# A change to a kernel

A Trainium2 kernel in raw Bass. Each change is traced through the code before it is run; then its result is given, and at the end why.

## The inputs

From the reference program:

~~~python
D_MODEL = 1024
BATCH = 1
SEQ = 128
DEPTH = 1
DEC_BATCH = 1
DEC_SEQ = 512
PAST_LEN = 128
GRID_W = 64
Q_BLOCK = 128
ROPE_THETA = 10000.0
LN_EPS = 1e-5
A_HEADS = 8
A_HEAD_DIM = 64
A_V_DIM = 2 * A_HEAD_DIM
B_HEADS = 16
B_KV_HEADS = 4
B_HEAD_DIM = 64
A_QK_W = A_HEADS * 2 * A_HEAD_DIM
A_V_W = A_HEADS * A_V_DIM
B_Q_W = B_HEADS * B_HEAD_DIM
B_KV_W = B_KV_HEADS * B_HEAD_DIM
IN_SPLITS = (A_QK_W, A_QK_W, A_V_W, B_Q_W, B_KV_W, B_KV_W, D_MODEL, D_MODEL)
IN_W = sum(IN_SPLITS)
IN_OFFSETS = [sum(IN_SPLITS[:i + 1]) for i in range(len(IN_SPLITS) - 1)]
N_GROUPS = 4
EXPERTS_PER_GROUP = 4
N_EXPERTS = N_GROUPS * EXPERTS_PER_GROUP
TOP_K_FINE = 2
EXPERT_FF = 512
DEEPNORM_ALPHA = (2 * DEPTH) ** 0.25
DEEPNORM_BETA = (8 * DEPTH) ** -0.25
kernel_name = "hybrid_diffattn_gqa_hiermoe_prefix_ctx_step"
~~~

The reference program's inputs, by name, type and shape:

~~~text
x_prompt: float32 [1, 128, 1024]
x_sample: float32 [1, 512, 1024]
cache_a_k: float32 [1, 1, 128, 8, 2, 64]
cache_a_v: float32 [1, 1, 128, 8, 128]
cache_b_k: float32 [1, 1, 128, 4, 64]
cache_b_v: float32 [1, 1, 128, 4, 64]
c: float32 [1, 1024]
c_ctx: float32 [1024]
w_ada: float32 [1, 1024, 6144]
b_ada: float32 [1, 6144]
w_in: float32 [1, 1024, 6656]
lambda_q1: float32 [1, 64]
lambda_k1: float32 [1, 64]
lambda_q2: float32 [1, 64]
lambda_k2: float32 [1, 64]
a_subln_g: float32 [1, 128]
b_q_g: float32 [1, 64]
b_k_g: float32 [1, 64]
w_br_a: float32 [1, 1024, 1024]
w_br_b: float32 [1, 1024, 1024]
w_o: float32 [1, 1024, 1024]
ln1_g: float32 [1, 1024]
ln1_b: float32 [1, 1024]
w_coarse: float32 [1, 1024, 4]
b_coarse: float32 [1, 4]
w_fine: float32 [1, 1024, 16]
b_fine: float32 [1, 16]
w_gate_up: float32 [1, 16, 1024, 1024]
w_down: float32 [1, 16, 512, 1024]
ln2_g: float32 [1, 1024]
ln2_b: float32 [1, 1024]
~~~

## The kernel

This version passes the check below. Parts that the changes do not touch are left out, as marked.

~~~python
import math
from contextlib import ExitStack
import numpy as np
import concourse.bass as bass
from concourse import mybir
F32 = mybir.dt.float32
F32R = mybir.dt.float32r
I32 = mybir.dt.int32
U32 = mybir.dt.uint32
ACT = mybir.ActivationFunctionType
ALU = mybir.AluOpType
AX = mybir.AxisListType
P = 128
D = 1024
KD = D // P
N_LAT = 512
N_CTX = 128
TL = N_LAT // P
NT = TL + 1
PROMPT = TL
GRID_W = 64
# ... lines 22 to 26 left out
NE = 16
NG = 4
# ... lines 29 to 31 left out
EPS = 1e-5
# ... lines 33 to 35 left out
CW = 512
NC_CH = 4
N_ADA = 6 * D // CW
# ... lines 39 to 43 left out
MAPS_A = 2 * A_HEADS
# ... lines 45 to 53 left out
def rsqrt(dve, link, y, v, half, shifted):
    link(dve.tensor_scalar(shifted, v.bitcast(I32), 1, None, ALU.logical_shift_right))
    link(dve.tensor_scalar(y.bitcast(I32), shifted, -1.0, float(RSQRT_MAGIC), ALU.mult, ALU.add))
    for _ in range(3):
        link(dve.tensor_tensor(half, y, y, ALU.mult))
        link(dve.scalar_tensor_tensor(half, half, -0.5, v, ALU.mult, ALU.mult))
        link(dve.scalar_tensor_tensor(y, half, 1.5, y, ALU.add, ALU.mult))
def rsqrt_column(dve, link, y, v, t, shifted):
    link(dve.tensor_scalar(shifted, v.bitcast(I32), 1, None, ALU.logical_shift_right))
    link(dve.tensor_scalar(y.bitcast(I32), shifted, -1.0, float(ROOT_MAGIC), ALU.mult, ALU.add))
    for a in ROOT_SCALES:
        link(dve.scalar_tensor_tensor(t, y, v, y, ALU.mult, ALU.mult))
        link(dve.scalar_tensor_tensor(y, t, 3 * a * a, y, ALU.subtract, ALU.mult))
def chain(eng, sem):
    count = [0]
    def link(ins):
        count[0] += 1
        ins.then_inc(sem, 1)
        eng.wait_ge(sem, count[0])
    return link
def over(ap, n, shape):
    return ap.unsqueeze(n).to_broadcast(shape)
def hybrid_step(nc, t):
    with ExitStack() as ctx:
        def sb(name, shape, dt=F32, stack=ctx):
            return stack.enter_context(nc.sbuf_tensor(name, shape, dt))
        def sem(name):
            return ctx.enter_context(nc.semaphore(name))
# ... lines 82 to 89 left out
        mod_scr = dram("modulation", (2, 6 * D))
        o_scr = dram("attention_out", (NT, P, D))
        ot_scr = dram("attention_turned", (KD, P, NT * P))
        x1_scr = dram("x_after_ln1", (NT, P, D))
        h2_scr = dram("h2_rows", (NT * P, D))
        pair_scr = dram("pair_rows", (2 * NT * P, D))
        ident = sb("identity", [P, P])
        pick_cols = sb("pick_cols", [P, 2])
        pick_rows = sb("pick_rows", [N_ADA, N_ADA, 2])
# ... lines 99 to 105 stand in the diff
        w_raw = sb("w_raw", [P, NC_CH, 2, CW])
        w_parts = [sb("w_parts0", [P, 2, NC_CH, 2, CW], F32R)]
# ... lines 108 to 113 left out
        lo_done = sem("w_lo_done")
# ... lines 115 to 119 left out
        pj_ready = sem("proj_ready")
        pj_free = [sem(f"proj_free{i}") for i in range(4)]
        tr_ready = sem("turned_ready")
        tr_free = [sem(f"turned_free{i}") for i in range(2)]
# ... lines 124 to 130 left out
        NB = len(blocks)
# ... lines 132 to 142 left out
        units = []
# ... lines 144 to 150 left out
        units = [("ada", -1, ci, 0) for ci in range(4)] + units
        N_EARLY = 4
        pj_no, n = {}, 0
# ... lines 154 to 157 left out
        N_PJ = n
# ... lines 159 to 168 stand in the diff
        N_TR = n
        def key_col(tt):
            return {PROMPT: NKEY, NT: N_LAT}.get(tt, tt * P)
        def bank(n):
            return pair[(n % 4) // 2][:, (n % 2) * CW:(n % 2 + 1) * CW]
        def turned(n):
            return pair[2 + n % 2]
        def first_of_block(i):
            return units[i][1] not in (None, -1) and not any(u[1] == units[i][1] for u in units[:i])
# ... lines 178 to 185 left out
        for i, (kind, b, ci, tt) in enumerate(units):
# ... lines 187 to 205 left out
        for i, (kind, b, ci, tt) in enumerate(units):
# ... lines 207 to 226 left out
        ada_early_in = [[sem(f"ada_early_in{i}_{c}") for c in range(NC_CH)] for i in range(2)]
# ... lines 228 to 234 stand in the diff
        h_done = sem("h_split")
# ... lines 236 to 251 left out
        h_hi = sb("h_hi", [P, KD, NT * P], F32R, s12)
        h_lo = sb("h_lo", [P, KD, NT * P], F32R, s12)
        mod_parts = sb("mod_parts", [P, 2, CW], F32, s12)
        cond_cols = sb("cond_columns", [P, KD, 32], F32, s12)
        bias12 = sb("ada_bias", [N_ADA, CW], F32, s12)
# ... lines 257 to 270 left out
        h_mod = sb("h_modulated", [P, KD, NT * P], F32, s1)
# ... lines 272 to 292 left out
        PR, RR, BLOCKS, GROUP, OST = 4, 16, 40, 4, 4
# ... lines 294 to 372 left out
        s4 = ExitStack()
# ... lines 374 to 380 left out
        rows = sb("rows", [P, NT, D], F32, s4)
        logit = sb("logits", [P, NT, NG + NE], F32, s4)
# ... lines 383 to 388 left out
        table = sb("words_of_slot", [P, TCOLS, 4], U32, s4)
        row_now = sb("rows_wanted", [P, 1], U32, s4)
# ... lines 391 to 401 stand in the diff
        s4a = ExitStack()
# ... lines 403 to 412 left out
        osh = sb("o_shift", [P, 8], I32, s4a)
# ... lines 414 to 426 stand in the diff
        yc = sb("second_expert_rows", [P, NT, D], F32, s7)
        zs = sb("z_sums", [P, NT], F32, s7)
        zm = sb("z_minus_mean", [P, NT], F32, s7)
# ... lines 430 to 437 stand in the diff
        oh_g = sb("group_pick", [P, NT, NG], F32, s5)
        ex = sb("exp_args", [P, NT, NG + 1], F32, s5)
# ... lines 440 to 473 left out
        yo = sb("expert_out_rows", [P, D], F32, s6)
        x1_c = sb("x1_rows_c", [P, D], F32, s6)
        s6.close()
        exp_in = sem("route_exp_in")
        exp_out = sem("route_exp_out")
        ones_done = sem("ones_done")
# ... lines 480 to 508 left out
        z_done = sem("z_done")
        zq_done = sem("z_squares_done")
        zr_done = sem("z_rstd_done")
        zn_done = sem("z_normed")
        zg_done = sem("z_scaled")
# ... lines 514 to 523 stand in the diff
        def landing(place, c):
            return ((w_raw, raw_in, NB), (raw_b, raw_b_in, 0), (raw_c, raw_c_in, 0))[place][0][:, c]
        def landed(place, turn, c):
            done, earlier = ((raw_in, NB), (raw_b_in, 0), (raw_c_in, 0))[place]
# ... lines 528 to 558 left out
        mg_done = sem("merge_steps")
# ... lines 560 to 565 stand in the diff
        x4_in = [sem(f"x_rows_in{i}") for i in range(2)]
        ya_done = sem("y_normed")
# ... lines 568 to 579 stand in the diff
        for b in range(4):
            last_no[B_WA + b] = N_PJ + NT * (b + 1) - 1
        last_no[NB - 2], last_no[NB - 1] = tail_no["wo", NT - 1, 0], tail_no["wo", NT - 1, 1]
        TR_O, TR_M, TR_H = N_TR, N_TR + NT, N_TR + 2 * NT
# ... lines 584 to 588 left out
        def _(sp):
# ... lines 590 to 596 left out
            def ada_weights(ci):
                if ci >= 2 and ci != 4:
                    sp.wait_ge(pj_ready, pj_no[ada_unit[ci - 2 if ci < 4 else ci - 1]] + 1)
                for c in range(NC_CH):
                    dst, done, _ = ada_place(ci, c)
                    sp.dma_start(dst, ada_chunk(ci, c)).then_inc(done, 16)
            for tt in range(NT):
                src = t["x_prompt"][0] if tt == PROMPT else t["x_sample"][0, tt * P:(tt + 1) * P]
# ... lines 605 to 608 left out
            for i, name in enumerate(("lambda_q1", "lambda_k1", "lambda_q2", "lambda_k2")):
                sp.dma_start(lam_in[:, i], t[name][0:1, :].to_broadcast([P, HD])).then_inc(lam_in_s, 16)
# ... lines 611 to 613 left out
            sp.dma_start(g_q[:], t["b_q_g"][0:1, :].to_broadcast([P, HD])).then_inc(cache_in, 16)
# ... lines 615 to 622 stand in the diff
                if b - 2 < N_ADA - 4:
                    ada_weights(b + 2)
                weights(b)
            sp.wait_ge(pj_ready, N_PJ)
# ... lines 627 to 657 left out
            sp.wait_ge(pj_ready, last_no[NB - 1] + 1)
            for c in range(NC_CH):
                sp.dma_start(raw_b[:, c], expert_chunk(0, 1, c)).then_inc(raw_b_in[c], 16)
            for c in range(NC_CH):
                sp.dma_start(raw_c[:, c], expert_chunk(1, 0, c)).then_inc(raw_c_in[c], 16)
            sp.wait_ge(tr_ready, N_TR2)
            sp.wait_ge(h2_st, 16 * NT)
            sp.wait_ge(x1_st[0], 16 * 3)
            sp.wait_ge(x1_st[1], 16 * 2)
            for tt in range(NT):
                sp.dma_start(xq[tt], x1_scr[tt]).then_inc(x_in[tt], 16)
            def expert_in(block, tile, r):
                q, place, _ = block
                e = sp.value_load(ctl[0:1, bass.ds(1 + tile, 1)], min_val=0, max_val=NE - 1)
                for c in range(NC_CH):
                    sp.wait_ge(lo_done, NC_CH * (NB + q - 3) + c + 1)
# ... lines 674 to 684 left out
            sp.wait_ge(moe_over, 1)
# ... lines 686 to 696 stand in the diff
                for c in range(NC_CH):
                    act.wait_ge(raw_in[c], 16 * (b + 1))
                    if b >= 2:
                        act.wait_ge(pj_ready, last_no[b - 2] + 1)
# ... lines 701 to 703 left out
            def after(i):
                kind = units[i][0]
                for j, n in zip(tst_no.get(i, []), tr_no[i]):
# ... lines 707 to 710 left out
                    act.activation(tst[:, j % TST, 0:nm, 0], turned(n)[:, 0:nm * P].rearrange("p (m q) -> p m q", q=P), ACT.Copy,
                                   scale=head_scale(kind)).then_inc(turned_hi, 1)
            def post(i):
# ... lines 714 to 731 left out
                if kind in ("bq", "bkv"):
# ... lines 733 to 738 left out
                    act.activation(sq[:, k % 2, 0:w], bank(n)[:, 0:w], ACT.Square).then_inc(sq_done, 1)
            act.wait_ge(const_in, 48)
# ... lines 741 to 759 stand in the diff
                                   bias=mod_t[:, k, 0:1], scale=mod_t[:, KD + k, 0:1]).then_inc(hm_done, 1)
            for i in range(N_EARLY, len(units)):
# ... lines 762 to 911 left out
            round_hidden(middle + 1)
# ... lines 913 to 933 stand in the diff
            def split_lo(b):
                for c in range(NC_CH):
                    dve.wait_ge(hi_done, NC_CH * b + c + 1)
                    dve.tensor_tensor(w_parts[b % 2][:, 1, c], w_raw[:, c], w_parts[b % 2][:, 0, c].bitcast(F32),
                                      ALU.subtract).then_inc(lo_done, 1)
# ... lines 939 to 1006 left out
            def after(i):
                kind, b, ci, tt = units[i]
                if i in tst_no:
                    n, j, nm = tr_no[i][0], tst_no[i][0], head_pairs(kind)
                    dve.wait_ge(turned_hi, j + 1)
                    dve.scalar_tensor_tensor(tst[:, j % TST, 0:nm, 1],
                                             turned(n)[:, 0:nm * P].rearrange("p (m q) -> p m q", q=P), head_scale(kind),
                                             tst[:, j % TST, 0:nm, 0].bitcast(F32), ALU.mult,
                                             ALU.subtract).then_inc(tr_free[n % 2], 1)
                if kind != "ada":
                    return
# ... lines 1018 to 1028 stand in the diff
                    m = ms_no[i]
                    if m >= 2:
                        dve.wait_ge(ms_st[m % 2], 16 * (m // 2))
                    dve.tensor_copy(mst[:, m % 2], turned(n)[0:2, 0:CW]).then_inc(tr_free[n % 2], 1)
# ... lines 1033 to 1041 left out
            for tt in range(NT):
# ... lines 1043 to 1045 left out
                link(last)
# ... lines 1047 to 1063 stand in the diff
                dve.wait_ge(hi_done, c + 1)
                dve.tensor_tensor(w_parts[0][:, 1, c], w_raw[:, c], w_parts[0][:, 0, c].bitcast(F32),
                                  ALU.subtract).then_inc(lo_done, 1)
                for k in (2 * c, 2 * c + 1):
                    dve.wait_ge(hm_done, k + 1)
# ... lines 1069 to 1079 stand in the diff
            after(len(units) - 1)
# ... lines 1081 to 1181 left out
            rest_merged(NT - 1)
# ... lines 1183 to 1201 stand in the diff
                    c = slice(h * CW, (h + 1) * CW)
                    dve.tensor_tensor(y[:, c], bank(n), bc[:, cnd, 0, c], ALU.mult).then_inc(pj_free[n % 4], 1)
                    dve.wait_ge(pj_free[n % 4], n // 4 + 1)
                    if h == 0:
                        dve.wait_ge(x4_in[tt % 2], 16 * (tt // 2 + 1))
                    link(dve.scalar_tensor_tensor(y[:, c], xr[:, tt % 2, c], ALPHA, y[:, c], ALU.mult, ALU.add))
# ... lines 1208 to 1244 stand in the diff
            def pick_max(dst, src, top):
                link(dve.tensor_reduce(top, src, AX.X, ALU.max))
# ... lines 1247 to 1295 left out
            link(dve.tensor_scalar(place_i[:, 0], slot_i[:], P - 1, None, ALU.bitwise_and))
            link(dve.tensor_scalar(place_i[:, 1], slot_i[:], 7, None, ALU.logical_shift_right))
            link(dve.tensor_copy(place[:], place_i[:]))
            tiles = tab[:, T_TILE:T_TILE + TILES]
            for i in range(2):
                link(dve.tensor_tensor(tile_words[:, i, :, 2], over(tiles, 1, [P, NT, TILES]),
                                       over(place[:, 1, :, i], 2, [P, NT, TILES]), ALU.is_equal))
                for w in range(3):
# ... lines 1304 to 1368 left out
            def combine(tt):
                cnd = 0 if tt == PROMPT else 1
                y = ya[:, tt]
                dve.wait_ge(y_in[tt], 32)
                link(dve.tensor_tensor(y, y, yc[:, tt], ALU.add))
                link(dve.tensor_tensor(y, y, g2[:, cnd], ALU.mult))
# ... lines 1375 to 1412 stand in the diff
                if n >= 4:
                    pe.wait_ge(pj_free[n % 4], n // 4)
# ... lines 1415 to 1417 left out
            def project(i):
# ... lines 1419 to 1423 left out
                if kind == "ada":
                    for kk in range(KD):
                        if kk % 2 == 0:
                            src, done, value = ada_place(ci, kk // 2)
                            pe.wait_ge(done, value)
                        g = kk % 4
                        last = pe.matmul(bank(n)[32 * g:32 * g + 32], cond_cols[:, kk], src[:, kk % 2],
                                         start=kk < 4, stop=kk >= 4)
# ... lines 1432 to 1459 stand in the diff
                    n = tr_no[i][0]
                    wait_turned(n)
# ... lines 1462 to 1469 stand in the diff
                        last = pe.matmul(out, pick_rows[:, ci], bias12[:], start=False, stop=True)
                    last.then_inc(tr_ready, 1)
                    return
                if i not in tst_no:
                    return
                if kind in ("ck", "cbk"):
                    pe.wait_ge(cache_in, 112)
                    src = cache[:, D:] if kind == "cbk" else cache[:, ci * CW:(ci + 1) * CW]
                elif i in rows_no:
                    pe.wait_ge(rows_done, rows_no[i])
                else:
                    pe.wait_ge(pj_free[pj_no[i] % 4], pj_no[i] // 4 + 1)
                if i in rr_no:
                    src = rr[:, rr_no[i] % 2]
                elif i in pst_no:
                    src = pst[:, pst_no[i] % 2]
                n = tr_no[i][0]
                wait_turned(n)
                for m in range(head_pairs(kind)):
                    last = pe.transpose(turned(n)[:, m * P:(m + 1) * P], src[:, m * P:(m + 1) * P], ident[:])
                last.then_inc(tr_ready, 1)
# ... lines 1491 to 1504 stand in the diff
                wait_turned(n)
# ... lines 1506 to 1523 stand in the diff
                pe.wait_ge(pj_free[i], (N_PJ + 3 - i) // 4)
            for i in range(2):
                pe.wait_ge(tr_free[i], (N_TR + 1 - i) // 2)
# ... lines 1527 to 1578 left out
            def turn_rows(n, src):
                wait_turned(n)
                for k in range(KD):
                    last = pe.transpose(turned(n)[:, k * P:(k + 1) * P], src[:, k * P:(k + 1) * P], ident[:])
                last.then_inc(tr_ready, 1)
# ... lines 1584 to 1599 left out
            for v in range(4 * NT):
# ... lines 1601 to 1609 left out
                cols = slice(tt * P, (tt + 1) * P)
                three_passes(bank(n), ot_hi[br][:, :, cols], ot_lo[br][:, :, cols], b, KD).then_inc(pj_ready, 1)
                if v == 0:
                    turn_o(1)
# ... lines 1614 to 1619 stand in the diff
                        n = tail_no["wo", tt, h]
                        b = NB - 2 + h
                        wait_bank(n)
                        pe.wait_ge(lo_done, NC_CH * (b + 1))
# ... lines 1624 to 1639 stand in the diff
            pe.wait_ge(tab_in, 32)
            for i in range(4):
                pe.wait_ge(pj_free[i], (N_PJ2 + 3 - i) // 4)
# ... lines 1643 to 1714 left out
        def _(pool):
# ... lines 1716 to 1829 left out
            pool.wait_ge(pj_ready, N_PJ + 4 * NT)
            for i in range(2):
                pool.dma_start(ln1[:, i], t["ln1_b" if i else "ln1_g"][0:1, :].to_broadcast([P, D])).then_inc(s4b_in, 16)
# ... lines 1833 to 1843 stand in the diff
            pool.wait_ge(h2_st, 16 * NT)
            pool.wait_ge(tr_ready, N_TR2)
            pool.dma_start(ln2_g, t["ln2_g"][0:1, :].to_broadcast([P, D])).then_inc(s7_in, 16)
            for c in range(2):
                pool.dma_start(g2[:, c], mod_scr[c:c + 1, 5 * D:6 * D].to_broadcast([P, D])).then_inc(s7_in, 16)
# ... lines 1849 to 1879 left out
            pool.wait_ge(y_free, middle + 1 + OFF)
# ... lines 1881 to 1890 stand in the diff
                pool.wait_ge(ms_st[s], 16 * (N_MS // 2))
# ... lines 1892 to 1898 left out
def shape_constants():
# ... lines 1900 to 1902 left out
    rows = np.repeat(np.arange(N_LAT // GRID_W, dtype=f), GRID_W)
    cols = np.tile(np.arange(GRID_W, dtype=f), N_LAT // GRID_W)
# ... lines 1905 to 1935 left out
~~~

## The check

Each version is built for the chip and then run in the instruction-level simulator with its race detector on. The run must end, and the outputs must be finite and agree with the reference within bounds. A version can fail by a data race, a semaphore race, a deadlock, NaN or inf, wrong values, a read of memory that it has not written, or a refusal by the build. The simulator fills memory that was never written with NaN and refuses most reads of bytes that still belong to an earlier tile.

## Change 1, to the kernel above

~~~diff
--- before.py
+++ after.py
@@ -99,7 +99,6 @@
         cond = sb("cond", [P, KD, 2])
         cond_t = sb("cond_tanh", [P, KD, 2])
         mod_t = sb("mod_transposed", [P, 2 * KD, 2])
-        mod_b = sb("mod_bias_turned", [P, 2 * KD, 2])
         lam_s = sb("lambda_sums", [P, 2])
         lam_e = sb("lambda_exps", [P, 2])
         nlam = sb("minus_lambda", [P, 1])
@@ -159,10 +158,10 @@
         last_no = {units[i][1]: pj_no[i] for i in sorted(pj_no)}
         GROUPS = {"q": 1, "k": 1, "bq": 1, "bkv": 1, "ck": 1, "cbk": 1, "ada": 1, "v": 0, "g": 0}
         tr_no, n = {}, 0
-        TR_BIAS, H_GROUP0 = 0, 1
-        for i in range(N_EARLY):
-            tr_no[i] = [H_GROUP0 + KD + i]
-        n = H_GROUP0 + KD + N_EARLY
+        tr_no[0], tr_no[1] = [0], [1]
+        H_GROUP0 = 2
+        tr_no[2], tr_no[3] = [H_GROUP0 + KD], [H_GROUP0 + KD + 1]
+        n = N_EARLY + KD
         for i in range(N_EARLY, len(units)):
             tr_no[i] = list(range(n, n + GROUPS[units[i][0]]))
             n += GROUPS[units[i][0]]
@@ -228,7 +227,6 @@
         ada_in = [sem(f"ada_in{c}") for c in range(NC_CH)]
         pick_done = sem("picks_built")
         mod_done = sem("mod_columns_done")
-        mod_b_done = sem("mod_bias_done")
         hm_done = sem("h_modulated_done")
         cond_silu = sem("cond_silu")
         norm_done = sem("x_normed")
@@ -391,11 +389,9 @@
         out_now = sb("rows_written", [P, 4], U32, s4)
         ctl = sb("control", [P, 1 + TILES], I32, s4)
         st4 = sb("row_stats", [P, 12], F32, s4)
-        mv4 = sb("row_mean_var", [P, 2], F32, s4)
-        va4 = sb("row_var", [P, 1], F32, s4)
-        rs4 = sb("row_rstd", [P, 1], F32, s4)
-        hf4 = sb("row_root_step", [P, 1], F32, s4)
-        sh4 = sb("row_shift", [P, 1], I32, s4)
+        va4 = sb("row_var", [P, 2], F32, s4)
+        hf4 = sb("row_root_step", [P, 2], F32, s4)
+        sh4 = sb("row_shift", [P, 2], I32, s4)
         before = sb("earlier_tokens", [P, P], F32, s4)
         ones = sb("ones", [P, P], F32, s4)
         tab = sb("tables", [P, TAB_W], F32, s4)
@@ -414,13 +410,20 @@
         gcol = sb("subln_gain", [P, 1], F32, s4a)
         s4a.close()
         s4b = ExitStack()
-        yb = sb("y_rows", [P, 2, D], F32, s4b)
+        YR = 3
+        yb = sb("y_rows", [P, YR, D], F32, s4b)
         xr = sb("x_rows", [P, 2, D], F32, s4b)
         ln1 = sb("ln1_gain_bias", [P, 2, D], F32, s4b)
         bc = sb("mod_rows", [P, 2, 3, D], F32, s4b)
         h2t = sb("h2_turned", [P, KD, P], F32, s4b)
         w_rt = sb("router_weights", [P, KD, NG + NE], F32, s4b)
         b_rt = sb("router_bias", [P, NG + NE], F32, s4b)
+        NR = NG + NE
+        mod_c = sb("shift2_scale2_rows", [4 * KD, P], F32, s4b)
+        w_rm = sb("router_weights_modulated", [P, KD, 4, NR], F32, s4b)
+        l_row = sb("logit_rows", [P, 4, NR], F32, s4b)
+        row_mv = sb("rows_mean_var", [P, NT + 1, 2, 2], F32, s4b)
+        row_r = sb("rows_rstd", [P, NT + 1, 2], F32, s4b)
         s4b.close()
         s7 = ExitStack()
         ya = sb("first_expert_rows", [P, NT, D], F32, s7)
@@ -430,8 +433,9 @@
         zq = sb("z_squares", [P, NT], F32, s7)
         zv = sb("z_var", [P, NT], F32, s7)
         zr = sb("z_rstd", [P, NT], F32, s7)
-        zt = sb("z_root_step", [P, 2], F32, s7)
-        zi = sb("z_root_bits", [P, 2], I32, s7)
+        zn = sb("z_shift", [P, NT], F32, s7)
+        zt = sb("z_root_step", [P, 1], F32, s7)
+        zi = sb("z_root_bits", [P, 1], I32, s7)
         s7.close()
         s5 = ExitStack()
         mc = sb("coarse_max", [P, NT], F32, s5)
@@ -514,10 +518,7 @@
         out_cleared = sem("out_set_to_bias")
         out_st = sem("out_stored")
         moe_over = sem("moe_over")
-        lnb_in = sem("ln2_bias_in")
-        zn_finished = sem("z_prompt_finished")
-        prompt_st = sem("prompt_out_stored")
-        ln2_g, g2, ln2_b = rows[:, 0], rows[:, 1:3], yo[:]
+        ln2_g, g2 = rows[:, 0], rows[:, 1:3]
         xq = [rows[:, 3], rows[:, 4], x1_b[:, 0], x1_b[:, 1], x1_c[:]]
         w_gu = t["w_gate_up"][0].rearrange("e (k p) n -> p e k n", p=P)
         w_dn = t["w_down"][0].rearrange("e (k p) n -> p e k n", p=P)
@@ -560,6 +561,7 @@
         mh_done = sem("merged_hi_done")
         mt_done = sem("merged_split")
         s4b_in = sem("ln1_router_in")
+        S4B_IN = 8 * 16
         tab_in = sem("tables_in")
         gate1_in = sem("gate1_in")
         mod_in = sem("shift2_scale2_in")
@@ -568,12 +570,17 @@
         x1_done = sem("x1_done")
         x1_st = [sem(f"x1_stored{i}") for i in range(2)]
         h2_done = sem("h2_done")
+        h2_last = sem("h2_last_done")
+        r2_done = sem("last_root_done")
         h2t_done = sem("h2_turned_done")
-        tail_no, n = {}, N_PJ + 4 * NT
+        tail_no, n = {"columns": N_PJ + 4 * NT}, N_PJ + 4 * NT + 1
         for tt in range(NT + 2):
             if tt < NT:
                 tail_no["wo", tt, 0], tail_no["wo", tt, 1] = n, n + 1
                 n += 2
+            if tt == 1:
+                tail_no["rows"] = n
+                n += 1
             if tt >= 2:
                 tail_no["L", tt - 2] = n
                 n += 1
@@ -615,8 +622,8 @@
             sp.dma_start(g_k[:], t["b_k_g"][0:1, :].to_broadcast([P, HD])).then_inc(cache_in, 16)
             sp.dma_start(cache[:, 0:D], t["cache_a_k"][0, 0].rearrange("s h n d -> s (h n d)")).then_inc(cache_in, 16)
             sp.dma_start(cache[:, D:], t["cache_b_k"][0, 0].rearrange("s h d -> s (h d)")).then_inc(cache_in, 16)
-            for tt in range(TL):
-                dst = t["y_sample"][0, tt * P:(tt + 1) * P]
+            for tt in range(NT):
+                dst = t["y_prompt"][0] if tt == PROMPT else t["y_sample"][0, tt * P:(tt + 1) * P]
                 sp.dma_start(dst, t["ln2_b"][0:1, :].to_broadcast([P, D])).then_inc(out_cleared, 16)
             weights(1)
             for b in range(2, NB - 4):
@@ -686,11 +693,7 @@
             for tt in range(NT):
                 sp.dma_start(ya[:, tt], pair_scr[tt * P:(tt + 1) * P]).then_inc(y_in[tt], 16)
                 sp.dma_start(yc[:, tt], pair_scr[(NT + tt) * P:(NT + tt + 1) * P]).then_inc(y_in[tt], 16)
-            sp.dma_start(ln2_b, t["ln2_b"][0:1, :].to_broadcast([P, D])).then_inc(lnb_in, 16)
-            sp.wait_ge(zn_finished, 1)
-            sp.dma_start(t["y_prompt"][0], ya[:, PROMPT]).then_inc(prompt_st, 16)
-            sp.wait_ge(out_st, 16 * TL)
-            sp.wait_ge(prompt_st, 16)
+            sp.wait_ge(out_st, 16 * NT)
         @block.scalar
         def _(act):
             def split_hi(b):
@@ -741,19 +744,18 @@
             act.activation(cond_t[:], cond[:], ACT.Tanh, scale=0.5).then_inc(cond_silu, 1)
             post(0)
             post(1)
-            for k in range(0, KD, 2):
+            for k in range(KD):
                 n = H_GROUP0 + k
                 act.wait_ge(tr_ready, n + 1)
                 act.copy(h_mod[:, k], turned(n)[:, 0:NT * P]).then_inc(tr_free[n % 2], 1)
             post(2)
             post(3)
+            act.wait_ge(mod_done, 4)
             for c in range(NC_CH):
                 act.wait_ge(raw_in[c], 16)
                 act.copy(w_parts[0][:, 0, c], w_raw[:, c]).then_inc(hi_done, 1)
-                if c == 0:
-                    act.wait_ge(mod_done, 4)
                 for k in (2 * c, 2 * c + 1):
-                    act.wait_ge(tr_free[(H_GROUP0 + k) % 2], (H_GROUP0 + k) // 2 + 1)
+                    act.wait_ge(tr_free[k % 2], (H_GROUP0 + k) // 2 + 1)
                     act.activation(h_mod[:, k, 0:N_LAT], h_mod[:, k, 0:N_LAT], ACT.Identity,
                                    bias=mod_t[:, k, 1:2], scale=mod_t[:, KD + k, 1:2])
                     act.activation(h_mod[:, k, N_LAT:], h_mod[:, k, N_LAT:], ACT.Identity,
@@ -913,21 +915,17 @@
             take_out(middle + 1, last_block(middle + 1)[0])
             def square_z(tt):
                 act.wait_ge(z_done, tt + 1)
-                act.activation(xq[tt], ya[:, tt], ACT.Square, bias=zm[:, tt:tt + 1],
+                act.activation(yc[:, tt], ya[:, tt], ACT.Square, bias=zm[:, tt:tt + 1],
                                accum_out=zq[:, tt:tt + 1]).then_inc(zq_done, 1)
             def norm_z(tt):
-                act.wait_ge(zr_done, tt // 2 + 1)
-                act.wait_ge(zg_done, tt + 1)
-                act.activation(ya[:, tt], yc[:, tt], ACT.Copy, scale=zr[:, tt:tt + 1]).then_inc(zn_done, 1)
-            square_z(0)
-            square_z(1)
-            norm_z(0)
-            norm_z(1)
-            square_z(2)
-            square_z(3)
-            norm_z(2)
-            norm_z(3)
-            square_z(4)
+                act.wait_ge(zr_done, tt + 1)
+                act.activation(yc[:, tt], ya[:, tt], ACT.Identity, bias=zn[:, tt:tt + 1],
+                               scale=zr[:, tt:tt + 1]).then_inc(zn_done, 1)
+            for tt in range(NT + 1):
+                if tt < NT:
+                    square_z(tt)
+                if tt:
+                    norm_z(tt - 1)
         @block.vector
         def _(dve):
             link = chain(dve, dve_link)
@@ -1018,11 +1016,11 @@
                 n = tr_no[i][0]
                 dve.wait_ge(tr_ready, n + 1)
                 if ci < 4:
-                    if ci == 0:
-                        dve.wait_ge(mod_b_done, 1)
-                        dve.wait_ge(tr_free[TR_BIAS % 2], 1)
-                    dst, bias = [m[:, 4 * ci:4 * ci + 4].rearrange("p k c -> p (k c)") for m in (mod_t, mod_b)]
-                    dve.tensor_tensor(dst, turned(n)[:, 0:8], bias, ALU.add).then_inc(tr_free[n % 2], 1)
+                    dst = mod_t[:, 4 * ci:4 * ci + 4].rearrange("p k c -> p (k c)")
+                    if ci < 2:
+                        dve.tensor_copy(dst, turned(n)[:, 0:8]).then_inc(tr_free[n % 2], 1)
+                    else:
+                        dve.tensor_scalar(dst, turned(n)[:, 0:8], 1.0, None, ALU.add).then_inc(tr_free[n % 2], 1)
                     dve.wait_ge(tr_free[n % 2], n // 2 + 1)
                     dve.nop().then_inc(mod_done, 1)
                 else:
@@ -1047,17 +1045,9 @@
                 link(dve.bn_aggr(mv[:, tt], stats[:, tt]))
             link(dve.tensor_scalar(var5[:], mv[:, :, 1], EPS, None, ALU.add))
             rsqrt(dve, link, rstd5[:], var5[:], half5[:], shift5[:])
-            dve.wait_ge(tr_ready, TR_BIAS + 1)
-            b4 = turned(TR_BIAS)[:, 0:4 * KD].rearrange("p (k c) -> p k c", c=2)
-            dve.tensor_copy(mod_b[:, 0:KD], b4[:, 0:KD]).then_inc(mod_b_done, 1)
-            dve.tensor_scalar(mod_b[:, KD:], b4[:, KD:], 1.0, None, ALU.add).then_inc(tr_free[TR_BIAS % 2], 1)
             for tt in range(NT):
                 dve.tensor_scalar(x5[:, tt], x5[:, tt], mv[:, tt, 0:1], rstd5[:, tt:tt + 1],
                                   ALU.subtract, ALU.mult).then_inc(norm_done, 1)
-            for k in range(1, KD, 2):
-                n = H_GROUP0 + k
-                dve.wait_ge(tr_ready, n + 1)
-                dve.tensor_copy(h_mod[:, k], turned(n)[:, 0:NT * P]).then_inc(tr_free[n % 2], 1)
             for i in range(N_EARLY):
                 after(i)
             for c in range(NC_CH):
@@ -1069,11 +1059,9 @@
                     link(dve.tensor_copy(h_hi[:, k], h_mod[:, k]))
                     dve.tensor_tensor(h_lo[:, k], h_mod[:, k], h_hi[:, k].bitcast(F32), ALU.subtract).then_inc(h_done, 1)
             for i in range(N_EARLY, len(units)):
-                if first_of_block(i) and i > N_EARLY:
+                if first_of_block(i):
                     split_lo(units[i][1] + 1)
                 post(i)
-                if i == N_EARLY + 1:
-                    split_lo(1)
                 if i - 2 >= N_EARLY:
                     after(i - 2)
             after(len(units) - 2)
@@ -1183,19 +1171,24 @@
             split_lo(NB - 1)
             def row_stats(src, h):
                 return dve.bn_stats(st4[:, 6 * h:6 * h + 6], src[:, h * CW:(h + 1) * CW])
-            def row_norm(src, dst, factor, shift, done):
-                link(dve.bn_aggr(mv4[:], st4[:]))
-                link(dve.tensor_scalar(va4[:], mv4[:, 1:2], EPS, None, ALU.add))
-                rsqrt_column(dve, link, rs4[:], va4[:], hf4[:], sh4[:])
-                link(dve.scalar_tensor_tensor(dst, src, mv4[:, 0:1], factor, ALU.subtract, ALU.mult))
+            def roots(j, c):
+                w = c.stop - c.start
+                link(dve.tensor_scalar(va4[:, 0:w], row_mv[:, j, c, 1], EPS, None, ALU.add))
+                if w == 1:
+                    rsqrt_column(dve, link, row_r[:, j, c], va4[:, 0:1], hf4[:, 0:1], sh4[:, 0:1])
+                else:
+                    rsqrt(dve, link, row_r[:, j, c], va4[:], hf4[:], sh4[:])
+            def norm_row(src, dst, j, layer, factor, shift, done):
+                link(dve.scalar_tensor_tensor(dst, src, row_mv[:, j, layer, 0:1], factor, ALU.subtract, ALU.mult))
                 sm, val = done
-                dve.scalar_tensor_tensor(dst, dst, rs4[:], shift, ALU.mult, ALU.add).then_inc(sm, 1)
+                dve.scalar_tensor_tensor(dst, dst, row_r[:, j, layer:layer + 1], shift, ALU.mult, ALU.add).then_inc(sm, 1)
                 dve.wait_ge(sm, val)
-            def first_norm(tt):
+            def first_sum(tt):
                 cnd = 0 if tt == PROMPT else 1
-                y = yb[:, tt % 2]
-                if tt >= 2:
-                    dve.wait_ge(x1_st[tt % 2], 16 * (tt // 2))
+                y = yb[:, tt % YR]
+                if tt >= YR:
+                    dve.wait_ge(x1_st[(tt - YR) % 2], 16 * ((tt - YR) // 2 + 1))
+                    dve.wait_ge(tr_ready, TR_H + tt - YR + 1)
                 for h in range(2):
                     n = tail_no["wo", tt, h]
                     dve.wait_ge(pj_ready, n + 1)
@@ -1208,37 +1201,71 @@
                     last = row_stats(y, h)
                 last.then_inc(ya_done, 1)
                 dve.wait_ge(ya_done, tt + 1)
-                dve.wait_ge(s4b_in, 6 * 16)
-                row_norm(y, y, ln1[:, 0], ln1[:, 1], (x1_done, tt + 1))
+                link(dve.bn_aggr(row_mv[:, tt, 1], st4[:]))
+            def first_norm(tt):
+                norm_row(yb[:, tt % YR], yb[:, tt % YR], tt, 1, ln1[:, 0], ln1[:, 1], (x1_done, tt + 1))
+            def second_sum(tt):
+                row_stats(yb[:, tt % YR], 0)
+                link(row_stats(yb[:, tt % YR], 1))
+                link(dve.bn_aggr(row_mv[:, tt + 1, 0], st4[:]))
             def second_norm(tt):
                 cnd = 0 if tt == PROMPT else 1
-                y = yb[:, tt % 2]
-                row_stats(y, 0)
-                link(row_stats(y, 1))
-                row_norm(y, rows[:, tt], bc[:, cnd, 2], bc[:, cnd, 1], (h2_done, tt + 1))
+                norm_row(yb[:, tt % YR], rows[:, tt], tt + 1, 0, bc[:, cnd, 2], bc[:, cnd, 1], (h2_done, tt + 1))
+            def modulate_router():
+                n = tail_no["columns"]
+                dve.wait_ge(pj_ready, n + 1)
+                cols = bank(n)[:, 0:4 * KD].rearrange("p (c m k) -> p k c m", c=2, m=2)
+                for i in range(4):
+                    last = dve.scalar_tensor_tensor(w_rm[:, :, i], over(cols[:, :, i % 2, 1 - i // 2], 2, [P, KD, NR]), 0.0 if i >= 2 else 1.0,
+                                                    w_rt[:], ALU.add, ALU.mult)
+                last.then_inc(pj_free[n % 4], 1)
+            def take_rows():
+                n = tail_no["rows"]
+                dve.wait_ge(pj_ready, n + 1)
+                both = bank(n)[:, 0:4 * NR].rearrange("p (i e) -> p i e", e=NR)
+                link(dve.tensor_scalar(l_row[:, 0:2], both[:, 0:2], -1.0, None, ALU.mult))
+                dve.tensor_tensor(l_row[:, 2:4], both[:, 2:4], over(b_rt[:], 1, [P, 2, NR]), ALU.add).then_inc(pj_free[n % 4], 1)
+                dve.wait_ge(pj_free[n % 4], n // 4 + 1)
             def take_logits(tt):
+                cnd = 0 if tt == PROMPT else 1
                 n = tail_no["L", tt]
                 dve.wait_ge(pj_ready, n + 1)
-                dve.wait_ge(s4b_in, 6 * 16)
-                dve.tensor_tensor(logit[:, tt], bank(n)[:, 0:NG + NE], b_rt[:], ALU.add).then_inc(pj_free[n % 4], 1)
+                dve.scalar_tensor_tensor(logit[:, tt], l_row[:, cnd], row_mv[:, tt + 1, 0, 0:1], bank(n)[:, 0:NR],
+                                         ALU.mult, ALU.add).then_inc(pj_free[n % 4], 1)
                 dve.wait_ge(pj_free[n % 4], n // 4 + 1)
+                link(dve.scalar_tensor_tensor(logit[:, tt], logit[:, tt], row_r[:, tt + 1, 0:1], l_row[:, 2 + cnd],
+                                              ALU.mult, ALU.add))
             dve.wait_ge(words_set, 4)
             link(dve.tensor_scalar(words[:, :, :, 0:2], words[:, :, :, 0:2].bitcast(U32), -1.0, float(NOBODY), ALU.mult, ALU.add))
             link(dve.tensor_copy(places[:], places[:].bitcast(U32)))
+            dve.memset(ones[:], 1.0).then_inc(ones_done, 1)
             dve.wait_ge(gate1_in, 32)
-            for tt in range(NT):
+            dve.wait_ge(s4b_in, S4B_IN)
+            modulate_router()
+            first_sum(0)
+            roots(0, slice(1, 2))
+            first_norm(0)
+            dve.wait_ge(mod_in, 64)
+            link(dve.tensor_scalar(bc[:, :, 2], bc[:, :, 2], 1.0, None, ALU.add))
+            for tt in range(1, NT):
+                second_sum(tt - 1)
+                first_sum(tt)
+                roots(tt, slice(0, 2))
                 first_norm(tt)
-                if tt == 0:
-                    dve.wait_ge(mod_in, 64)
-                    link(dve.tensor_scalar(bc[:, :, 2], bc[:, :, 2], 1.0, None, ALU.add))
-                second_norm(tt)
-                if tt >= 1:
-                    take_logits(tt - 1)
+                if tt == 1:
+                    take_rows()
+                if tt == NT - 1:
+                    second_sum(tt)
+                    roots(NT, slice(0, 1))
+                    dve.nop().then_inc(r2_done, 1)
+                if tt >= 2:
+                    take_logits(tt - 2)
+                second_norm(tt - 1)
+            take_logits(NT - 2)
             take_logits(NT - 1)
-            dve.wait_ge(h2_done, NT)
+            dve.wait_ge(h2_done, NT - 1)
             dve.wait_ge(x1_st[0], 16 * 3)
             dve.wait_ge(x1_st[1], 16 * 2)
-            dve.memset(ones[:], 1.0).then_inc(ones_done, 1)
             dve.wait_ge(tab_in, 32)
             lc, lf = logit[:, :, 0:NG], logit[:, :, NG:].rearrange("p t (g e) -> p t g e", g=NG)
             w4 = over(tab[:, T_PRI:T_PRI + NG], 1, [P, NT, NG])
@@ -1375,38 +1402,23 @@
                 dve.wait_ge(x_in[tt], 32)
                 link(dve.scalar_tensor_tensor(y, xq[tt], ALPHA, y, ALU.mult, ALU.add, accum_out=zs[:, tt:tt + 1]))
                 dve.tensor_scalar(zm[:, tt:tt + 1], zs[:, tt:tt + 1], -1.0 / D, None, ALU.mult).then_inc(z_done, 1)
-                dve.wait_ge(z_done, tt + 1)
-            def root_z(c):
-                n = c.stop - c.start
-                dve.wait_ge(zq_done, c.stop)
+            def root_z(tt):
+                c = slice(tt, tt + 1)
+                dve.wait_ge(zq_done, tt + 1)
                 link(dve.tensor_scalar(zv[:, c], zq[:, c], 1.0 / D, EPS, ALU.mult, ALU.add))
-                y = zr[:, c]
-                if n == 1:
-                    rsqrt_column(dve, link, y, zv[:, c], zt[:, 0:1], zi[:, 0:1])
-                else:
-                    rsqrt(dve, link, y, zv[:, c], zt[:, 0:n], zi[:, 0:n])
-                    dve.nop().then_inc(zr_done, 1)
+                rsqrt_column(dve, link, zr[:, c], zv[:, c], zt[:], zi[:])
+                dve.tensor_tensor(zn[:, c], zm[:, c], zr[:, c], ALU.mult).then_inc(zr_done, 1)
             def gain_z(tt):
-                dve.scalar_tensor_tensor(yc[:, tt], ya[:, tt], zm[:, tt:tt + 1], ln2_g, ALU.add, ALU.mult).then_inc(zg_done, 1)
-            def finish_z(tt):
-                dve.wait_ge(lnb_in, 16)
-                dve.wait_ge(zg_done, tt + 1)
-                dve.scalar_tensor_tensor(ya[:, tt], yc[:, tt], zr[:, tt:tt + 1], ln2_b, ALU.mult, ALU.add).then_inc(zn_finished, 1)
+                dve.wait_ge(zn_done, tt + 1)
+                dve.tensor_tensor(ya[:, tt], yc[:, tt], ln2_g, ALU.mult).then_inc(zg_done, 1)
             dve.wait_ge(s7_in, 48)
-            combine(0)
-            gain_z(0)
-            combine(1)
-            gain_z(1)
-            root_z(slice(0, 2))
-            combine(2)
-            gain_z(2)
-            combine(3)
-            gain_z(3)
-            root_z(slice(2, 4))
-            combine(4)
-            gain_z(4)
-            root_z(slice(4, 5))
-            finish_z(4)
+            for tt in range(NT + 2):
+                if tt < NT:
+                    combine(tt)
+                if tt >= 2:
+                    gain_z(tt - 2)
+                if 1 <= tt <= NT:
+                    root_z(tt - 1)
         @block.tensor
         def _(pe):
             def wait_bank(n):
@@ -1432,28 +1444,19 @@
                     last.then_inc(pj_ready, 1)
                     return
                 if first_of_block(i):
-                    pe.wait_ge(lo_done, NC_CH * (b + 1))
+                    if i != N_EARLY:
+                        pe.wait_ge(lo_done, NC_CH * (b + 1))
                 for kk in range(KD):
                     hi, lo = w_parts[b % 2][:, 0, kk // 2, kk % 2], w_parts[b % 2][:, 1, kk // 2, kk % 2]
-                    last = times_rows(i, kk, hi, lo)
+                    first, end = kk == 0, kk == KD - 1
+                    if i == N_EARLY:
+                        pe.wait_ge(lo_done, kk // 2 + 1)
+                        pe.wait_ge(h_done, kk + 1)
+                    a_hi, a_lo = h_hi[:, kk, tt * P:(tt + 1) * P], h_lo[:, kk, tt * P:(tt + 1) * P]
+                    pe.matmul(bank(n), a_hi, hi, start=first, stop=False)
+                    pe.matmul(bank(n), a_hi, lo, start=False, stop=False)
+                    last = pe.matmul(bank(n), a_lo, hi, start=False, stop=end)
                 last.then_inc(pj_ready, 1)
-            def times_rows(i, kk, hi, lo):
-                out, tt = bank(pj_no[i]), units[i][3]
-                a_hi, a_lo = h_hi[:, kk, tt * P:(tt + 1) * P], h_lo[:, kk, tt * P:(tt + 1) * P]
-                pe.matmul(out, a_hi, hi, start=kk == 0, stop=False)
-                pe.matmul(out, a_hi, lo, start=False, stop=False)
-                return pe.matmul(out, a_lo, hi, start=False, stop=kk == KD - 1)
-            def project_first(group):
-                for i in group:
-                    wait_bank(pj_no[i])
-                for kk in range(KD):
-                    hi, lo = w_parts[0][:, 0, kk // 2, kk % 2], w_parts[0][:, 1, kk // 2, kk % 2]
-                    pe.wait_ge(lo_done, kk // 2 + 1)
-                    pe.wait_ge(h_done, kk + 1)
-                    for i in group:
-                        last = times_rows(i, kk, hi, lo)
-                        if kk == KD - 1:
-                            last.then_inc(pj_ready, 1)
             def turn(i):
                 kind, b, ci, tt = units[i]
                 if kind == "ada":
@@ -1462,8 +1465,11 @@
                     pe.wait_ge(pj_free[pj_no[i] % 4], pj_no[i] // 4 + 1)
                     if ci < 4:
                         for j in range(4):
-                            last = pe.matmul(turned(n)[:, 2 * j:2 * j + 2], mod_parts[:, ci % 2, j * P:(j + 1) * P],
-                                             pick_cols[:], start=True, stop=True)
+                            out = turned(n)[:, 2 * j:2 * j + 2]
+                            pe.matmul(out, mod_parts[:, ci % 2, j * P:(j + 1) * P], pick_cols[:], start=j == 0, stop=False,
+                                      skip_group_check=True)
+                            last = pe.matmul(out, bias12[:, j * P:(j + 1) * P], pick_rows[:, ci], start=False, stop=True,
+                                             skip_group_check=True)
                     else:
                         out = turned(n)[0:2, 0:CW]
                         pe.matmul(out, pick_cols[:], mod_parts[:, ci % 2], start=True, stop=False)
@@ -1491,14 +1497,10 @@
             pe.wait_ge(cond_silu, 2)
             pe.wait_ge(const_in, 48)
             pe.wait_ge(pick_done, 2)
-            for ci in range(N_EARLY):
-                for j in range(4):
-                    c0 = 2 * (4 * ci + j)
-                    last = pe.matmul(turned(TR_BIAS)[:, c0:c0 + 2], bias12[:, j * P:(j + 1) * P], pick_rows[:, ci],
-                                     start=True, stop=True)
-            last.then_inc(tr_ready, 1)
             project(0)
             project(1)
+            turn(0)
+            turn(1)
             pe.wait_ge(norm_done, NT)
             for k in range(KD):
                 n = H_GROUP0 + k
@@ -1506,18 +1508,14 @@
                 for tt in range(NT):
                     last = pe.transpose(turned(n)[:, tt * P:(tt + 1) * P], x5[:, tt, k * P:(k + 1) * P], ident[:])
                 last.then_inc(tr_ready, 1)
-            turn(0)
-            turn(1)
             project(2)
             project(3)
             turn(2)
             turn(3)
-            project_first(range(N_EARLY, N_EARLY + 3))
-            for i in range(N_EARLY + 3, len(units)):
+            for i in range(N_EARLY, len(units)):
                 project(i)
-                if i == N_EARLY + 3:
-                    turn(N_EARLY)
-                turn(i - 2)
+                if i - 2 >= N_EARLY:
+                    turn(i - 2)
             turn(len(units) - 2)
             turn(len(units) - 1)
             for i in range(4):
@@ -1614,6 +1612,10 @@
                 if v >= 3 * NT + 1:
                     turn_merged(v - 3 * NT - 1)
             turn_merged(NT - 1)
+            n = tail_no["columns"]
+            wait_bank(n)
+            pe.wait_ge(s4b_in, S4B_IN)
+            pe.transpose(bank(n)[:, 0:4 * KD], mod_c[:], ident[0:4 * KD, 0:4 * KD]).then_inc(pj_ready, 1)
             for tt in range(NT + 2):
                 if tt < NT:
                     for h in range(2):
@@ -1624,16 +1626,23 @@
                         pe.wait_ge(tr_free[(TR_M + tt) % 2], (TR_M + tt) // 2 + 1)
                         cols = slice(tt * P, (tt + 1) * P)
                         three_passes(bank(n), ot_hi[0][:, :, cols], ot_lo[0][:, :, cols], b, KD).then_inc(pj_ready, 1)
+                if tt == 1:
+                    n = tail_no["rows"]
+                    wait_bank(n)
+                    pe.wait_ge(pj_free[tail_no["columns"] % 4], tail_no["columns"] // 4 + 1)
+                    pe.wait_ge(ones_done, 1)
+                    for k in range(KD):
+                        last = pe.matmul(bank(n)[:, 0:4 * NR], ones[:], w_rm[:, k].rearrange("p i e -> p (i e)"), start=k == 0, stop=k == KD - 1)
+                    last.then_inc(pj_ready, 1)
                 if tt >= 2:
                     q = tt - 2
-                    pe.wait_ge(s4b_in, 6 * 16)
-                    pe.wait_ge(h2_done, q + 1)
-                    turn_rows(TR_H + q, rows[:, q])
+                    pe.wait_ge(x1_done, q + 1)
+                    turn_rows(TR_H + q, yb[:, q % YR])
                     n = tail_no["L", q]
                     wait_bank(n)
                     pe.wait_ge(tr_free[(TR_H + q) % 2], (TR_H + q) // 2 + 1)
                     for k in range(KD):
-                        last = pe.matmul(bank(n)[:, 0:NG + NE], h2t[:, k], w_rt[:, k], start=k == 0, stop=k == KD - 1)
+                        last = pe.matmul(bank(n)[:, 0:NR], h2t[:, k], w_rm[:, k, 0 if q == PROMPT else 1], start=k == 0, stop=k == KD - 1)
                     last.then_inc(pj_ready, 1)
             pe.wait_ge(mask_done, 1)
             pe.wait_ge(ones_done, 1)
@@ -1833,11 +1842,24 @@
             for w, b, c0, c1 in (("w_coarse", "b_coarse", 0, NG), ("w_fine", "b_fine", NG, NG + NE)):
                 pool.dma_start(w_rt[:, :, c0:c1], t[w][0].rearrange("(k p) n -> p k n", p=P)).then_inc(s4b_in, 16)
                 pool.dma_start(b_rt[:, c0:c1], t[b][0:1, :].to_broadcast([P, c1 - c0])).then_inc(s4b_in, 16)
-            pool.wait_ge(s4b_in, 6 * 16)
+            for c in range(2):
+                pool.dma_start(mod_c[2 * KD * c:2 * KD * (c + 1)], mod_scr[c, 3 * D:5 * D].rearrange("(k p) -> k p", p=P)).then_inc(s4b_in, 16)
+            pool.wait_ge(s4b_in, S4B_IN)
             for tt in range(NT):
                 pool.wait_ge(x1_done, tt + 1)
-                pool.dma_start(x1_scr[tt], yb[:, tt % 2]).then_inc(x1_st[tt % 2], 16)
-                pool.wait_ge(h2_done, tt + 1)
+                pool.dma_start(x1_scr[tt], yb[:, tt % YR]).then_inc(x1_st[tt % 2], 16)
+                if tt == NT - 1:
+                    pool.wait_ge(r2_done, 1)
+                    h2 = rows[:, tt]
+                    pool.tensor_scalar(h2, yb[:, tt % YR], row_mv[:, NT, 0, 0:1], row_r[:, NT, 0:1],
+                                       ALU.subtract, ALU.mult).then_inc(h2_last, 1)
+                    pool.wait_ge(h2_last, 1)
+                    pool.tensor_tensor(h2, h2, bc[:, 0 if tt == PROMPT else 1, 2], ALU.mult).then_inc(h2_last, 1)
+                    pool.wait_ge(h2_last, 2)
+                    pool.tensor_tensor(h2, h2, bc[:, 0 if tt == PROMPT else 1, 1], ALU.add).then_inc(h2_last, 1)
+                    pool.wait_ge(h2_last, 3)
+                else:
+                    pool.wait_ge(h2_done, tt + 1)
                 pool.dma_start(h2_scr[tt * P:(tt + 1) * P], rows[:, tt]).then_inc(h2_st, 16)
             pool.wait_ge(x1_st[0], 48)
             pool.wait_ge(x1_st[1], 32)
@@ -1881,10 +1903,10 @@
             store_rows(middle + 1, 0)
             pool.wait_ge(xs_in, 16 * (middle + 3))
             pool.nop().then_inc(moe_over, 1)
-            pool.wait_ge(out_cleared, 16 * TL)
-            for tt in range(TL):
-                dst = t["y_sample"][0, tt * P:(tt + 1) * P]
-                pool.wait_ge(zn_done, tt + 1)
+            pool.wait_ge(out_cleared, 16 * NT)
+            for tt in range(NT):
+                dst = t["y_prompt"][0] if tt == PROMPT else t["y_sample"][0, tt * P:(tt + 1) * P]
+                pool.wait_ge(zg_done, tt + 1)
                 pool.dma_start(dst, ya[:, tt], accum_op=ALU.add).then_inc(out_st, 16)
             for s in range(2):
                 pool.wait_ge(vst_st[s], vst_total[s])
~~~

### Trace

1. Hunks in order.
   - `mod_b` and `mod_b_done` go.
   - Turned groups are renumbered: 0, 1, then H at 2 to 9, then 10, 11.
   - `mv4` and `rs4` go; `va4`, `hf4`, `sh4` become two wide.
   - `yb` gets `YR = 3` slots. `mod_c`, `w_rm`, `l_row`, `row_mv`, `row_r` are added in `s4b`.
   - `zn` is added; `zt` and `zi` narrow.
   - `lnb_in`, `zn_finished`, `prompt_st` and `ln2_b` go. `S4B_IN` is 128.
   - `tail_no` gains "columns" and "rows".
   - The prompt output is now preset with the bias and accumulated.
   - ScalarE copies all eight H groups. The z pipeline is rewritten.
   - VectorE drops the bias columns and splits its norms into `first_sum`, `roots`, `second_sum`.
   - TensorE adds the bias in `turn`, drops `project_first`, and multiplies turned x1 by `w_rm`.
   - Pool loads `mod_c` and computes the last h2.

2. Early turned groups. TensorE runs turn(0), turn(1), H 2 to 9, turn(2), turn(3), which matches numbers 0 to 11. Group 2 needs `tr_free[0]` >= 1, from VectorE `after(0)`, which follows the norms and not the H groups. Group 10 needs 5, from groups 0, 2, 4, 6, 8. ScalarE for k=0 waits `tr_free[0]` >= 2 (groups 0 and 2); for k=7 it waits `tr_free[1]` >= 5 (1, 3, 5, 7, 9). Can `mod_done` 4 deadlock? ScalarE issues post(2) and post(3) before that wait, and VectorE reaches `after(3)` without needing `hi_done`. No cycle.

3. Bias inside the accumulation. For j=0, `start=j == 0` clears the bank's bits and writes columns 0:2; the bias matmul then adds. For j=1 no start is given: bits of columns 2:4 are clear, so the first matmul overwrites and the second adds. The Trainium skill's PSUM page describes this idiom (first_mm only once, disjoint columns). `bias12` and the picks are covered by `const_in` 48 and `pick_done` 2. Scale columns (ci 2, 3) get +1.0.

4. First block. `project(4)` waits `lo_done` kk//2+1 and `h_done` kk+1. VectorE now runs `split_lo(1)` before post(4). It needs `hi_done` 5 to 8 from a ScalarE loop that is left out; the printed lines show no cycle.

5. Bank numbers in the tail. With base N_PJ+20: columns 20, wo0 21 and 22, wo1 23 and 24, rows 25, wo2 26 and 27, L0 28. TensorE issues in that order, and VectorE frees in the same order: `modulate_router`, first_sum(0), first_sum(1), `take_rows`, first_sum(2), take_logits(0). The last are L2 at tt=4, then L3 and L4 on both sides.

6. Router arithmetic. `mod_c` rows are (c, m, k), with m=0 shift and m=1 scale. i=0,1 select m=1 with +1.0; i=2,3 select m=0 with 0.0. The logit is (L - mean*S)*r + shift sum + bias, which is right. Each VectorE instruction has one PSUM tensor. `s4b_in` counts 2+4+2 = 8 DMAs, that is 128.
   Are the `mod_scr` bytes 3D:5D stored before the `mod_c` load? They are ada chunks 6 to 9, so m = 2 to 5 if m counts from chunk 4. VectorE's waits at m=6 and m=7 (`ms_st` >= 48 each) cover them. TensorE waits for every `tr_free` before attention, and Pool waits `pj_ready` N_PJ+20. Ordered.

7. Root indices. roots(tt, 0:2) covers second variance of tt-1 and first of tt. roots(0, 1:2) and roots(5, 0:1) are the ends. take_logits(3) reads row 4 and take_logits(4) row 5, both computed by then.

8. `yb` reuse. At tt=3 VectorE overwrites slot 0 and waits
   `dve.wait_ge(x1_st[(tt - YR) % 2], 16 * ((tt - YR) // 2 + 1))`, so `x1_st[0]` >= 16, meant for the store of tile 0. Pool issues `pool.dma_start(x1_scr[tt], yb[:, tt % YR]).then_inc(x1_st[tt % 2], 16)`: tiles 0, 2, 4 raise `x1_st[0]`. Is store 2 held until store 0 has landed?
   - Pool before store 2 waits `x1_done` 3 and `h2_done` 2. Neither depends on store 0.
   - VectorE's first_sum(2) has no `x1_st` wait, because `tt >= YR` is false. In the earlier code `if tt >= 2` waited for store 0 before `x1_done` 3 could rise, so only one store per semaphore was in flight.
   - Now `x1_done` 3 comes from first_norm(2), before first_sum(3) waits. Stores 0 and 2 may both be in flight when VectorE waits for 16.

   So part increments of store 2 can fill the count to 16 while some of store 0's engines still read slot 0. The DMA page of the Trainium skill warns of exactly this, two DMAs in flight on one semaphore, and denies order between DMAs. `tr_ready` covers TensorE's read only.

9. The same at tt=4: `x1_st[1]` >= 16 is meant for tile 1, while store 3 is released by `x1_done` 4 from first_norm(3), with no prior wait on store 1. Both waits are open.

10. Last h2 on Pool. VectorE signals `r2_done`, and Pool reads `yb[:, 1]`, `row_mv`, `row_r`, `bc`. VectorE then waits `h2_done` 4 and the `x1_st` totals before routing, which writes `s5` buffers over the `s4b` start. Pool's three operations come after its x1 store, so those waits do not cover them. Slot 1 begins 4096 bytes in; the full `s5` size and where `tab_in` is issued are left out. A possible data race, later than step 8.

11. Pool operations themselves: each waits on `h2_last` before the next, all in SBUF. Legal. `ones` is set earlier; its readers wait `ones_done`.

12. The z pipeline. ScalarE runs sq0, sq1, norm0, sq2, norm1, through norm4. VectorE's root_z(tt) waits `zq_done` tt+1, which follows `z_done` tt+1, so `zm` is complete despite the removed self-wait. gain_z(0) at tt=2 needs norm0, which needs root_z(0) at tt=1. No cycle. z*r + (-mean)*r is correct, and the bias comes from the preset output, guarded by `out_cleared` 80.

13. Weighing. Arithmetic, numbering and progress hold on the printed lines. The first fault met is step 8: a wait on `x1_st[0]` that increments of two unordered stores can meet, present on the first reuse of `yb`. Stores usually land well before, so a detector looking only at the actual timing could miss it; one working from order reports it. The Pool overlap of step 10 ranks second. A semaphore race is the forecast.

Verdict before the run: it fails with a semaphore race (chance of passing: 35 in 100).

### Result

The version failed with a semaphore race.

~~~text
SemaphoreRace: DVE (I-5586) waits for semaphore $248 x1_stored0 >= 16, which can be met by Pool (I-12662) (incremented it to 16) and also by Pool (I-12670) (incremented it to 32): on hardware the wait may pass after either.
~~~

## Trying a fix

Step 8 found it: I-5586 is the wait for 16 in `first_sum(3)`, I-12662 store 0, I-12670 store 2. Pool must hold each later store until its semaphore's earlier one has landed; that also covers step 9's `x1_st[1]` and leaves the totals 48 and 32 valid.

~~~diff
--- before.py
+++ after.py
@@ -1848,4 +1848,6 @@
             for tt in range(NT):
                 pool.wait_ge(x1_done, tt + 1)
+                if tt >= 2:
+                    pool.wait_ge(x1_st[tt % 2], 16 * (tt // 2))
                 pool.dma_start(x1_scr[tt], yb[:, tt % YR]).then_inc(x1_st[tt % 2], 16)
                 if tt == NT - 1:
~~~

Stores 2, 3 and 4 now follow the full counts 16, 16 and 32, so their increments come after those that VectorE's waits of 16 count. No semaphore or byte is added, and the awaited stores are already issued, so no cycle arises. The main risk is step 10: Pool's last h2 may still read slot 1 or `bc` while routing buffers are written, which depends on left-out sizes and waits. Chance of passing: 66 in 100.

The patched version failed with a data race.

~~~text
RaceCondition: Single-core race (core 0)
WRITE(x1_rows_c) without proper synchronization with prior op READ(logit_rows) which is DVE instruction #1272, but this WRITE is only synchronized with DVE instructions through #1271. The current op is SDMA packets on HWDGE queue of SP (qSPDynamicHW) engines 0,1,2,3,4,5,6,7,8,9,10,11,12,13,14,15 (#263 on engine 0).
Prior Instruction I-5724 : DVE TensorScalarPtr wait:S[proj_ready]>=113 out=[dt.float32@logits_set+60:[[100, 128], [1, 20]]] in=[dt.float32@logit_rows_set+20:[[80, 128], [1, 20]], dt.float32@rows_mean_var_set+16:[[24, 128], [1, 1]], dt.float32@psum_pair0_set:[[1024, 128], [1, 20]]] op0=AluOpType.mult reverse0=False op1=AluOpType.add reverse1=False apply_transpose=False is_tensor_scalar_addr=False is_scalar_tensor_tensor=True is_tensor_tensor_scan=False negate_second_output=False  update:S[proj_free0]++1
[cut]
~~~

### A second try, on top of the first

The semaphore race is gone and a fault it hid now shows. The cut message names SP's write of `x1_rows_c`, `xq[4]`, over `l_row`. The prior read, I-5724, is VectorE's `take_logits(3)`: `logits` +60, and 113 means group 112. SP's waits reach only #1271, likely the end of `second_norm(3)`. Formerly `h2_st` at 16*NT implied `h2_done` 5 from VectorE; now the last h2 comes from Pool after `r2_done`, before the last logits, and the new `l_row` lies under `x1_c`. The second multiply of `take_logits(4)` must finish too, so one signal after it serves, which also implies TensorE's `w_rm` reads. The mirrored slip is VectorE's lowered `h2_done` wait, which leaves Pool's reads of `yb` and `bc` unordered before routing; `h2_last` 3 restores that order.

~~~diff
--- before.py
+++ after.py
@@ -573,4 +573,5 @@
         h2_last = sem("h2_last_done")
         r2_done = sem("last_root_done")
+        logits_done = sem("logits_done")
         h2t_done = sem("h2_turned_done")
         tail_no, n = {"columns": N_PJ + 4 * NT}, N_PJ + 4 * NT + 1
@@ -672,4 +673,5 @@
             sp.wait_ge(x1_st[0], 16 * 3)
             sp.wait_ge(x1_st[1], 16 * 2)
+            sp.wait_ge(logits_done, 1)
             for tt in range(NT):
                 sp.dma_start(xq[tt], x1_scr[tt]).then_inc(x_in[tt], 16)
@@ -1264,5 +1266,7 @@
             take_logits(NT - 2)
             take_logits(NT - 1)
+            dve.nop().then_inc(logits_done, 1)
             dve.wait_ge(h2_done, NT - 1)
+            dve.wait_ge(h2_last, 3)
             dve.wait_ge(x1_st[0], 16 * 3)
             dve.wait_ge(x1_st[1], 16 * 2)
~~~

The nop follows a multiply whose completion `link` already awaited, so SP's five loads come after every logit read. Pool's three steps need only `r2_done` and earlier stores, and VectorE raises `r2_done` before it waits, so no cycle arises. One semaphore is added where the change dropped four and added two. What remains is a left-out writer over the longer `s4b` area, or a value error not yet reached. Chance of passing: 77 in 100.

The patched version passed the check.

The patched version passed, though not on a chip. The run of the first try confirms the store wait, which gives up two same-parity stores in flight; a semaphore per slot would not. The second try misplaces the trigger: the old `take_logits(3)` also followed `h2_done` 5 (`take_logits(tt - 1)` after `second_norm(tt)`). The new `l_row` is the cause, and `logits_done` cures it. `h2_last` 3 rests on left-out sizes, is not proven alone, and could stand later, before the first overlapping write.

## Why change 1 failed

The deciding rule for the first fault is the message's, and the DMA page of the Trainium skill agrees: two DMAs in flight on one semaphore can fill a count with part increments. Beside a DMA's increment that a wait counts, an increment that it does not count is safe only if it is ordered after the wait or after the increments that are counted. Before the change VectorE's own wait at tile 2 gave that order.

The second rule is that a load may take over bytes that another engine reads only after a signal that follows their last reader. `h2_st` never followed the last logits, in either version. Before the change `take_logits` read `b_rt` from `s4b`, and that version passed; the added `l_row` is a late-read buffer on bytes that `x1_c` takes over. A wait on `pj_free` would not be enough, because the first multiply of `take_logits` raises it and the second still reads `l_row`.

On a chip VectorE could overwrite slot 0 while store 0 still reads it, giving a wrong `x1_scr[0]` (not run).

The trace in hindsight. Step 8 decided the first result and holds. Step 9, the same fault on `x1_st[1]` with stores 1 and 3, is not named by the message but is cured by the same lines.

The trace missed the second fault. Step 10 looked at who writes over the `s4b` bytes after the logits, but asked it only of the `s5` buffers and Pool's reads; the fault lay between SP's loads into `xq` and VectorE's reads of `l_row`. Step 6 checked the values of the logits and not when their operands are last read.

Step 10's own overlap was never reported, and the patched version orders it with `dve.wait_ge(h2_last, 3)`; whether it was real depends on the unprinted `s5` size. Step 2 leaned on the left-out `wait_turned`, and step 4 leaned on a left-out ScalarE loop.

To carry over. When a buffer gains a slot, check for each wait on a store's semaphore that any store which the wait does not count is issued only after that wait, or after the counted stores have landed. Here a semaphore for each slot would also give that order. When a change adds a buffer to a region that is reused later, find its last reader and check that whoever reuses the bytes waits for it.
